# A change to a kernel

A Trainium2 kernel in raw Bass. Each change is traced through the code before it is run; then its result is given, and at the end why.

## The inputs

From the reference program:

~~~python
D_MODEL = 1024
BATCH = 1
SEQ = 512
DEPTH = 1
CTX_LEN = 256
GRID_W = 64
CHUNK = 64
EPS = 1e-6
GLA_HEADS = 4
GLA_DK = 64
GLA_DV = 128
GLA_INNER = GLA_HEADS * GLA_DV
GLA_RANK = 16
GLA_GATE_NORM = 16.0
SSD_HEADS = 8
SSD_P = 64
SSD_N = 64
SSD_GROUPS = 2
SSD_INNER = SSD_HEADS * SSD_P
SSD_CONV_DIM = SSD_INNER + 2 * SSD_GROUPS * SSD_N
CONV_K = 3
D_MIX = GLA_INNER + SSD_INNER
D_FF = -(-8 * D_MODEL // (3 * 256)) * 256
PROJ_SIZES = (GLA_HEADS * GLA_DK, GLA_HEADS * GLA_DK, GLA_INNER, GLA_INNER, 2 * GLA_RANK,
              SSD_INNER, SSD_CONV_DIM, 2 * SSD_HEADS)
D_IN_PROJ = sum(PROJ_SIZES)
PROJ_SPLITS = tuple(int(s) for s in np.cumsum(PROJ_SIZES)[:-1])
DEPTH_2 = 2
N_BRANCH = 4
BRANCH_WIDTH = 256
HEAD_DIM = 64
N_HEADS = BRANCH_WIDTH // HEAD_DIM
MLA_Q_RANK = 256
MLA_KV_RANK = 128
MLA_NOPE_DIM = 64
MLA_ROPE_DIM = 32
MLA_V_DIM = BRANCH_WIDTH // N_HEADS
ROPE_BASE = 10000.0
CONV_CH = BRANCH_WIDTH
CONV_WIDTH = 31
FORGET_BIAS_INIT = 3.0
TOP_K = 2
def setup_inputs(seed=0):
    out = dict(first_inputs(seed))
    for name, value in second_inputs(seed + 1).items():
        if name != "x":
            out[name + "_2"] = value
    return out
def setup_inputs(seed=0):
    import zlib
    import numpy as np
    out = dict(_drawn_inputs(seed))
    spreads = {}
    factors = {'conv_b': 4.02,
     'gla_bg_f': 2.769,
     'gla_bg_b': 2.969,
     'b_gate_2': 8.0,
     'b_forget_2': 56.232,
     'mla_q_norm_2': 8.0,
     'mla_kv_norm_2': 8.0,
     'conv_b_2': 6.546,
     'conv_ln_g_2': 7.291,
     'conv_ln_b_2': 8.0,
     'b_router_group_2': 4.623,
     'b_router_expert_2': 6.121}
    for name, (base, spread) in spreads.items():
        noise = np.random.default_rng([zlib.crc32(name.encode()), seed]).standard_normal(out[name].shape)
        drawn = base * np.exp(spread * noise) if base else spread * noise
        out[name] = jnp.asarray(drawn.astype(out[name].dtype))
    for name, factor in factors.items():
        out[name] = (out[name] * factor).astype(out[name].dtype)
    return out
~~~

## The kernel

This version passes the check below. Parts that the changes do not touch are left out, as marked.

~~~python
from contextlib import ExitStack, contextmanager
import numpy as np
import concourse.bass as bass
from concourse import mybir
F32 = mybir.dt.float32
F32R = mybir.dt.float32r
I32 = mybir.dt.int32
U32 = mybir.dt.uint32
ALU = mybir.AluOpType
ACT = mybir.ActivationFunctionType
AX = mybir.AxisListType
P = 128
D = 1024
KD = D // P
LAT, CTX = 512, 256
# ... lines 16 to 32 left out
H2 = 4
# ... lines 34 to 36 left out
CW = 31
# ... lines 38 to 53 left out
def build(nc, t):
    with ExitStack() as ctx:
# ... lines 56 to 61 left out
        def S(name):
            table = ring_sems if name in RING else layer_sems if inside["now"] else block_sems
            if name not in table:
                spare = [s for n, s in block_sems.items() if n not in taken] if table is layer_sems else []
                if spare:
                    n = next(n for n in block_sems if n not in taken)
                    taken.add(n)
                    table[name] = block_sems[n]
                else:
                    table[name] = ctx.enter_context(nc.semaphore(name if table is not layer_sems else "layer_" + name))
            return table[name]
# ... lines 73 to 83 left out
        ps = ctx.enter_context(nc.psum_tensor("banks", [P, 8, HB], F32))
# ... lines 85 to 93 left out
        ident_r = sb("ident", [P, P], F32R)
        ident = ident_r[:, :].bitcast(F32)
# ... lines 96 to 153 left out
        def hi_cols(s, row, c0, w):
            r = 4 * (s % 2) + 2 * row + c0 // CTX
# ... lines 156 to 165 left out
        def split_lo(dve, n, q, s):
            dve.wait_ge(S("unit_hi"), s[0] + 1)
            nc.vector.tensor_tensor(unit_of(ring_r, n, q), unit_of(ring, n, q), hi_unit(s[1]).bitcast(F32), ALU.subtract).then_inc(S("unit_lo"), 1)
# ... lines 169 to 171 left out
        def parts_lo(dve, name, hi, src, lo, at=0):
            for i, (h, x, l) in enumerate(zip(hi, src, lo)):
                dve.wait_ge(S(name + "_hi"), at + i + 1)
                nc.vector.tensor_tensor(l, x, h.bitcast(F32), ALU.subtract).then_inc(S(name + "_lo"), 1)
# ... lines 176 to 190 left out
        def A_r(at, *shape):
            return cut(at, *shape, of=arena_r)[0]
# ... lines 193 to 267 left out
        up_x_all = A_r(18432, KD, LAT)
        up_x_hi = [A_r(18432 + LAT * k, LAT) for k in range(KD)]
        hT_lat = [hT[:, k, 0:LAT] for k in range(KD)]
        hT_lo = [hT_r[:, k, 0:LAT] for k in range(KD)]
        hid_hi = A_r(13312, 2, LAT)
        hid_lo = A_r(2048, FT, LAT)
# ... lines 274 to 276 left out
        def consts_pool(pool):
            g = nc.gpsimd
            ident, causal = A(24000, P), A(24128, P)
            for dst, v in ((ident, 0.0), (u_le, 1.0), (u_ge, 1.0), (u_lt, 1.0), (n_ge, -1.0), (ones, 1.0),
# ... lines 281 to 286 left out
            tri(ident, 1, ALU.not_equal, 1.0)
# ... lines 288 to 293 left out
            for m, m_r in ((ident, ident_r), (causal, causal_r)):
# ... lines 295 to 308 left out
        def mod_act(act):
# ... lines 310 to 320 left out
            for u in range(MOD_UNITS):
# ... lines 322 to 332 left out
                if u == 3 + NT:
                    nc.scalar.activation(stat[:, 8:8 + NT], stat[:, 0:NT], ACT.Sqrt, bias=eps_a[:, :], scale=1.0 / D).then_inc(S("pre_rms"), 1)
        def mod_pe(pe):
            pe.sem_inc(S("chunk_free"), SLOTS)
            pe.wait_ge(S("cond_in"), 48)
            nc.tensor.transpose(ps[:, 5, 0:64], mod_tmp[0:64, :], ident[0:64, 0:64]).then_inc(S("cond_acc"), 1)
# ... lines 339 to 362 left out
            nc.tensor.transpose(ps[:, 7, 0:38], gain_tmp[0:38, :], ident[0:38, 0:38])
            nc.tensor.transpose(ps[:, 7, 64:118], convw_tmp[0:54, :], ident[0:54, 0:54]).then_inc(S("cols_acc"), 1)
        def mod_dve(dve):
# ... lines 366 to 369 left out
            V.tensor_tensor(c_parts[:, :, 2:4], c_silu, c_parts[:, :, 0:2].bitcast(F32), ALU.subtract).then_inc(S("cond_lo"), 1)
            V.tensor_copy(bias_c, ps[:, 5, 16:64])
            V.tensor_tensor(pair_sum[0:4, :], ident[0:4, 0:2], ident[0:4, 2:4], ALU.add)
            dve.drain()
            dve.sem_inc(S("mod_col"), 2)
            by_cond = mod_c.rearrange("p (r c) -> p c r", r=2)
            def low(u, h):
                dve.wait_ge(S("mod_hi"), 2 * u + h + 1)
                V.tensor_tensor(mod_half(ring_r, u, h), mod_half(ring, u, h), mod_hi[h].bitcast(F32), ALU.subtract).then_inc(S("mod_lo"), 1)
# ... lines 379 to 383 left out
            def columns(u):
                dve.wait_ge(S("mod_turn"), u + 1)
                V.tensor_tensor(by_cond[:, 4 * u:4 * u + 4, :], ps[:, 4 + u % 2, 0:8].rearrange("p (c r) -> p c r", r=2),
                                bias_c[:, 4 * u:4 * u + 4][:, :, None].to_broadcast([P, 4, 2]), ALU.add).then_inc(S("mod_col"), 1)
# ... lines 388 to 410 left out
        def post_diag_act(act):
            for k in range(2 * KD):
                last = nc.scalar.activation(post_diag[:, k, :], ident[:, :], ACT.Copy, scale=post_c[:, k:k + 1])
# ... lines 414 to 423 left out
        def rms_act(act, name, rows, junk):
            n = len(rows)
            for i, row in enumerate(rows):
                nc.scalar.activation(junk, row, ACT.Square, accum_out=stat[:, i:i + 1])
                act.drain()
            nc.scalar.activation(stat[:, 8:8 + n], stat[:, 0:n], ACT.Sqrt, bias=eps_a[:, :], scale=1.0 / D).then_inc(S(name + "_rms"), 1)
        def rms_dve(dve, name, rows, dst, head, at, count):
# ... lines 431 to 436 left out
            for i, row in list(enumerate(rows))[at:at + count]:
                V.tensor_scalar(dst[:, i, :], row, stat[:, 16 + i:17 + i], None, ALU.mult).then_inc(S(name + "_hat"), 1)
        def turn_pe(pe, name, src, tiles, need, bank0=0, nk=KD, nb=2):
# ... lines 440 to 442 left out
            for k in range(nk):
                for t0 in range(0, tiles, 4):
                    if g >= nb:
                        pe.wait_ge(S(name + "_free"), g - nb + 1)
                    for i in range(t0, min(t0 + 4, tiles)):
                        last = nc.tensor.transpose(ps[:, bank0 + g % nb, (i - t0) * P:(i - t0 + 1) * P],
                                                   src[:, i, k * P:(k + 1) * P], ident[:, :])
# ... lines 450 to 459 left out
        def x_turn_pe(pe, name, need, i, bank):
            pe.wait_ge(S(need), i + 1)
            for k in range(KD):
                last = nc.tensor.transpose(ps[:, bank + k // 4, (k % 4) * P:(k % 4 + 1) * P], x_res[:, i, k * P:(k + 1) * P], ident[:, :])
# ... lines 464 to 467 left out
        def modulated(chunk):
            def write(k, t0, w, src):
                r = 48 if t0 >= LT else 0
                return nc.scalar.activation(hT[:, k, t0 * P:t0 * P + w], src, ACT.Identity,
                                            scale=cols[:, r + 8 * (chunk + 1) + k:r + 8 * (chunk + 1) + k + 1],
# ... lines 473 to 481 left out
        xh_lat = [A_r(10240 + LAT * k, LAT) for k in range(4)] + [A_r(LAT * k, LAT) for k in range(4)]
        xh_ctx = [A_r(8192 + CTX * k, CTX) for k in range(KD)]
# ... lines 484 to 486 left out
        def wu_hi(u):
            return A_r((6144 if u < 16 else 21124) + 2 * HB * (u % 2), 2, HB)
# ... lines 489 to 502 left out
        def proj_lo_dve(dve, u):
            dve.wait_ge(S("proj_hi"), u + 1)
            nc.vector.tensor_tensor(wu_of(ring_r, u), wu_of(ring, u), wu_hi(u)[:, :, 0:wu_width(u)].bitcast(F32), ALU.subtract).then_inc(S("proj_lo"), 1)
        def x_parts_dve(dve):
            V = nc.vector
            for k in range(KD):
# ... lines 509 to 512 left out
                for h, (s0, sw) in zip(xh[k], strips):
                    last = V.tensor_tensor(hT_r[:, k, s0:s0 + sw], hT[:, k, s0:s0 + sw], h.bitcast(F32), ALU.subtract)
# ... lines 515 to 524 left out
        def proj_pe(pe):
# ... lines 526 to 528 left out
            def small_step():
                pe.wait_ge(S("gate_in"), 8 * 16)
                pe.wait_ge(S("proj_free"), 14)
                for i in range(NT):
                    last = mm(ps[:, 7, 16 * i:16 * (i + 1)], [(dt_t[:, tok_of(i)], ident[0:2 * GR, GR:2 * GR]), (ones[0:1, :], dt_b[0:1, :])])
# ... lines 534 to 577 left out
        def proj_act(act):
            A_ = nc.scalar.activation
            nc.scalar.preload_act_table_set(EXP_LN)
            def dt_logs():
# ... lines 582 to 585 left out
                A_(sp_t1[:, 0:96], sp_t1[:, 0:96], ACT.Exp, scale=-1.0)
# ... lines 587 to 589 left out
            def logit_logs(j):
# ... lines 591 to 595 left out
                A_(sp_t1, sp_t1, ACT.Exp, scale=-1.0)
# ... lines 597 to 659 left out
        def proj_dve(dve):
# ... lines 661 to 686 left out
            def logit_out(j):
                dve.wait_ge(S("logit_log"), j + 1)
                V.scalar_tensor_tensor(g_log[:, j, :], ps[:, 6 + j % 2, :], 0.0, sp_t2, ALU.min, ALU.subtract).then_inc(S("logit_free"), 1)
# ... lines 690 to 703 left out
        def proj_dt_dve(dve):
# ... lines 705 to 717 left out
            V.tensor_tensor(sp_t2[:, 96:192], sp_t1[:, 0:96], sp_t2[:, 96:192], ALU.subtract)
# ... lines 719 to 723 left out
            V.scalar_tensor_tensor(dt_a, dt_sp, -1.0, a_neg[:, None, :].to_broadcast([P, NT, 16]), ALU.mult, ALU.mult)
        SCAN = [(0, 4), (0, 5), (0, 0), (0, 1), (0, 2), (0, 3), (1, 5), (1, 4), (1, 3), (1, 2), (1, 1), (1, 0)]
        up_to = (u_le, u_ge)
        def ssd_prep_pe(pe):
            for i in range(NT):
# ... lines 729 to 731 left out
                for k in range(4):
                    nc.tensor.transpose(ps[:, b, k * P:(k + 1) * P], xbc[:, k, tok_of(i)], ident[:, :])
                nc.tensor.transpose(ps[:, b + 1, 0:P], xbc[:, 4, tok_of(i)], ident[:, :]).then_inc(S("xb_acc"), 1)
# ... lines 735 to 751 left out
        def ssd_prep_dve(dve):
            V = nc.vector
            V.memset(s_cz, 0.0)
            V.tensor_tensor(s_gt, u_ge[:, :], ident[:, :], ALU.subtract)
# ... lines 756 to 759 left out
        def heads(v, n, w):
            return v[:, :, None].to_broadcast([P, n, w])
        past_of = (s_gt, u_lt[:, :])
        def scan_pe(pe):
# ... lines 764 to 783 left out
            for n, (d, i) in enumerate(SCAN):
# ... lines 785 to 788 left out
                if lat:
                    for j in range(2):
                        nc.tensor.transpose(ps[:, 7, j * P:(j + 1) * P], g_k[:, j * P:(j + 1) * P], ident[:, :])
                        last = nc.tensor.transpose(ps[:, 7, 256 + j * P:256 + (j + 1) * P], g_q[:, j * P:(j + 1) * P], ident[:, :])
# ... lines 793 to 823 left out
        def scan_act(act):
# ... lines 825 to 828 left out
            for n, (d, i) in enumerate(SCAN):
# ... lines 830 to 835 left out
                A_(g_half, ps[:, 0, 256:512], ACT.Copy, scale=0.5)
                A_(g_ecol, ps[:, 7, 0:2], ACT.Exp, scale=0.5 / GATE_NORM).then_inc(S("gla_half"), 1)
# ... lines 838 to 845 left out
                A_(g_eq, g_dist, ACT.Exp, scale=1.0 / GATE_NORM)
                A_(g_ek, g_dist, ACT.Exp, scale=-1.0 / GATE_NORM).then_inc(S("gla_exp"), 1)
# ... lines 848 to 858 left out
                if n + 1 < len(SCAN) and SCAN[n + 1][1] < LT:
                    d, i = SCAN[n + 1]
                    for h in range(SH):
                        last = A_(s_au[:, h, :], up_to[d][:, :], ACT.Copy, scale=dt_a[:, i, SH * d + h:SH * d + h + 1])
                    last.then_inc(S("ssd_au"), 1)
        def scan_dve(dve):
# ... lines 865 to 867 left out
            for n, (d, i) in enumerate(SCAN):
# ... lines 869 to 887 left out
                V.tensor_tensor(g_dist, ps[:, 0, 0:256], g_half, ALU.subtract).then_inc(S("gla_dist"), 1)
# ... lines 889 to 891 left out
                V.tensor_tensor(s_sm[:, 24:32], s_sm[:, 8:16], s_sm[:, 0:8], ALU.subtract).then_inc(S("ssd_wd"), 1)
# ... lines 893 to 901 left out
                if lat:
                    V.tensor_tensor(s_xdt.rearrange("p (h k) -> p h k", h=SH), xs, heads(dt, SH, 64), ALU.mult)
                    V.tensor_tensor(s_scm, s_sc[:, i, :, :], up_to[d][:, None, :].to_broadcast([P, SG, P]), ALU.mult)
                    dve.drain()
                if lat:
                    dve.wait_ge(S("ssd_l"), m)
                    for g in range(SG):
                        last = V.tensor_tensor(s_w[:, 4 * g:4 * (g + 1), :], s_l[:, 4 * g:4 * (g + 1), :],
                                               s_scm[:, g:g + 1, :].to_broadcast([P, 4, P]), ALU.mult)
                    last.then_inc(S("ssd_w"), 1)
                    dve.wait_ge(S("gla_att"), m)
                    V.tensor_tensor(g_att, ps[:, 0, :].rearrange("p (h k) -> p h k", h=GH),
                                    up_to[d][:, None, :].to_broadcast([P, GH, P]), ALU.mult).then_inc(S("gla_attm"), 1)
# ... lines 915 to 926 left out
                for g in range(SG):
                    r = slice(64 * g, 64 * (g + 1))
                    st = s_st[r, :].rearrange("p (h k) -> p h k", h=4)
                    V.tensor_tensor(st, st, s_sm[r, 32 + 4 * g:36 + 4 * g][:, :, None].to_broadcast([64, 4, 64]), ALU.mult)
# ... lines 931 to 945 left out
        def merge_pool(pool):
            g = nc.gpsimd
            pool.wait_ge(S("merge_in"), 32)
            for i in range(LT):
                g.tensor_tensor(v3(r_silu[:, i, :], GV), v3(r_silu[:, i, :], GV), norm_rows[:, None, 0:128].to_broadcast([P, GH, GV]), ALU.mult).then_inc(S("merge_r"), 1)
# ... lines 951 to 979 left out
        def merge_act(act):
            A_ = nc.scalar.activation
            def rooted(i):
# ... lines 983 to 988 left out
                A_(mstat[:, 24 + 6 * i:28 + 6 * i], mstat[:, 6 * i:6 * i + 4], ACT.Sqrt, bias=eps_a[:, :], scale=1.0 / GV)
                A_(mstat[:, 28 + 6 * i:30 + 6 * i], mstat[:, 6 * i + 4:6 * i + 6], ACT.Sqrt, bias=eps_a[:, :], scale=1.0 / 256).then_inc(S("merge_rms"), 1)
# ... lines 991 to 1006 left out
        def out_pe(pe):
            def turned(i):
                pe.wait_ge(S("merged"), i + 1)
                for k in range(KD):
                    last = nc.tensor.transpose(ps[:, 2 * i + k // 4, (k % 4) * P:(k % 4 + 1) * P], o_mix[:, i, k * P:(k + 1) * P], ident[:, :])
# ... lines 1012 to 1019 left out
            def hat_turned(i):
                pe.wait_ge(S("ffn_hat"), i + 1)
                for k in range(KD):
                    last = nc.tensor.transpose(ps[:, 2 * i + k // 4, (k % 4) * P:(k % 4 + 1) * P], xf_hat[:, i, k * P:(k + 1) * P], ident[:, :])
                    if k % 4 == 3:
                        last.then_inc(S("ffn_turn_acc"), 1)
            pe.sem_inc(S("unit_used"), 2)
# ... lines 1027 to 1045 left out
        def post_root(act, name, i):
            nc.scalar.activation(stat[:, 40 + i:41 + i], stat[:, 36 + i:37 + i], ACT.Identity, bias=eps_a[:, :], scale=1.0 / D)
            act.drain()
            nc.scalar.activation(stat[:, 8 + i:9 + i], stat[:, 32 + i:33 + i], ACT.Sqrt, bias=stat[:, 40 + i:41 + i], scale=1.0 / D).then_inc(S(name + "_rms"), 1)
# ... lines 1050 to 1058 left out
        def out_act(act):
            def modulated_tile(i):
                for k in range(KD):
                    if k % 4 == 0:
                        act.wait_ge(S("ffn_turn_acc"), 2 * i + k // 4 + 1)
                    last = nc.scalar.activation(hT[:, k, tok_of(i)], ps[:, 2 * i + k // 4, (k % 4) * P:(k % 4 + 1) * P], ACT.Identity,
                                                scale=cols[:, 32 + k:33 + k], bias=cols[:, 24 + k:25 + k])
                    if k % 4 == 3:
                        last.then_inc(S("ffn_turn_free"), 1)
            for i in range(LT):
# ... lines 1069 to 1077 left out
                nc.scalar.activation(stat[:, 20 + i:21 + i], stat[:, i:i + 1], ACT.Sqrt, bias=eps_a[:, :], scale=1.0 / D).then_inc(S("ffn_rms"), 1)
# ... lines 1079 to 1083 left out
        def out_dve(dve):
# ... lines 1085 to 1090 left out
            def parts(i):
                for b in range(2):
# ... lines 1093 to 1096 left out
                    V.tensor_tensor(hT_r[:, at, tok_of(i)], hT[:, at, tok_of(i)], up_x_all[:, at, tok_of(i)].bitcast(F32), ALU.subtract).then_inc(S("up_x_lo"), 1)
# ... lines 1098 to 1150 left out
        def up_dve(dve):
            dve.sem_inc(S("ffn_free"), 4)
# ... lines 1153 to 1188 left out
        def down_dve(dve):
            V = nc.vector
            for k in range(FT):
                dve.wait_ge(S("unit_hi"), U_DN + k + 1)
                V.tensor_tensor(hid_lo[:, k, :], hid[:, k, :], hid_hi[:, k % 2, :].bitcast(F32), ALU.subtract)
                V.tensor_tensor(down_unit(ring_r, k), down_unit(ring, k), hi_unit(k).bitcast(F32), ALU.subtract)
# ... lines 1195 to 1210 left out
                if i >= 2:
                    x_turn_act(act, "down_turn", i - 2, 2 * (i - 2))
            for i in (LT - 2, LT - 1):
                x_turn_act(act, "down_turn", i, 2 * i)
        yT = A(0, 4, 2, LAT)
        ln_row = A(4096, 2, D)
        z0 = A(6144, LT, 420)
        cq_t = A(7824, 2, LAT)
        ckv_t = A(8848, LAT)
        q_raw = A(9360, LT, H2, MD)
        k_raw = A(10896, LT, H2, MD)
        v_mla = A(12432, LT, H2, P)
        mq_t = A(14480, H2, LAT)
        mk_t = A(16528, H2, LAT)
        rope_t = A(18576, 4, 256)
        mla_p = A(19600, 2, LAT)
        mla_pt = [A(20624, LT, LAT), A(22672, LT, LAT)]
        rows_tmp = A(24720, P)
        s_q = A(6144, H2, LAT)
        s_k = A(8192, 2, LAT)
        s_v = A(9216, LT, H2, P)
        f_q = A(11264, H2, LAT)
        f_k = A(13312, 2, LAT)
        f_v = A(14336, LT, H2, P)
        hp = A(16384, 2, LAT + CW - 1)
        c_acc = A(5120, 2, LAT)
        c_sig = A(18492, 2, LAT)
        c_sq = c_sig
        c_rs = A(16384, LAT)
# ... lines 1240 to 1246 stand in the diff
        px_hi = [A_r(1024 + LAT * k, LAT) for k in range(4)] + [A_r(19516 + LAT * k, LAT) for k in range(4)]
        px_lo = [A_r(3072 + LAT * k, LAT) for k in range(2)] + [A_r(20540 + LAT * k, LAT) for k in range(2, KD)]
        gx_hi = [A_r(20480 + LAT * k, LAT) for k in range(KD)]
        w_br = A(6144, 4, 2, D)
        merged = A(14336, KD, LAT)
        mg_hi = A_r(6144, KD, LAT)
        mg_lo = A_r(14336, KD, LAT)
        gate_s = A(18432, 2, LAT)
        yT_lo = A_r(0, 4, 2, LAT)
        yb_hi = A_r(19456, 2, LAT)
        wb_hi = A_r(4096, 2, HB)
        w_br_lo = A_r(6144, 4, 2, D)
        w_rt = A(10240, KD, 36)
        b_rt = A(10528, 2)
        lgT = A(10532, LAT)
        lg = A(6468, LT, 36)
        gp8 = A(11044, LT, 8)
        over_t = A(11080, MORE, NE)
        past_t = A(11300, 2 * LT, MORE)
        wo_hi = A_r(20480, 4, 2, HB)
        gmx = A(6644, LT, 8)
        gix = A(6676, LT * 8).bitcast(U32).rearrange("p (a b) -> p a b", a=LT)
        emx = A(6708, LT, 8)
        eix = A(6740, LT * 8).bitcast(U32).rearrange("p (a b) -> p a b", a=LT)
        gex = A(6772, LT, 4)
        gohm = A(6788, LT, 4)
        gsel = A(6804, LT, 4, 8)
        ing = A(6932, LT, 8)
        grp_p = A(6964, LT)
# ... lines 1276 to 1307 left out
        xt_hi = A_r(10440, 2, KD, CAP)
# ... lines 1309 to 1312 left out
        ht_hi = A_r(12040, 2, 2, CAP)
        ht_lo = A_r(24136, 2, 2, CAP)
        dn_hi = A_r(0, 2, D)
# ... lines 1316 to 1328 left out
        f_bias = sb("f_bias", [P, H2])
        f_log = sb("f_log", [P, LT, H2])
        f_tmp = sb("f_tmp", [P, LT, H2])
# ... lines 1332 to 1347 left out
        def yb_open_pool(pool):
            for c in range(2):
                nc.gpsimd.dma_start(y_rows[2 * LAT:2 * LAT + 1, 0:P], ident[0:1, :]).then_inc(S(f"yb_out{c}"), 16)
                pool.wait_ge(S(f"yb_out{c}"), 16)
        def rope_act(act):
# ... lines 1353 to 1357 left out
            nc.scalar.activation(rope[:, 0, :, :], ang[:, 1, :, :], ACT.Sin, scale=-1.0, bias=half_pi[:, :])
        def rope_pe(pe):
            pe.wait_ge(S("pos_float"), 1)
            nc.tensor.transpose(ps[:, 6, 0:LT], pos_f[:, :], ident[0:LT, 0:LT]).then_inc(S("pos_acc"), 1)
        def rope_dve(dve):
# ... lines 1363 to 1380 left out
            for part in (6.28125, 1.935005187988281e-3, 3.019915981956753e-7):
                V.scalar_tensor_tensor(a, n, -part, a, ALU.mult, ALU.add)
# ... lines 1383 to 1388 left out
        def layer_const_act(act, lay, j):
# ... lines 1390 to 1394 left out
            else:
                act.dma_start(f_bias[:, :], at_layer("b_forget_2", lay).broadcast_to([P, H2])).then_inc(S("rows_in"), 16)
# ... lines 1397 to 1407 left out
        def mla_pe(pe, R):
# ... lines 1409 to 1412 left out
            def z0_turned(i):
# ... lines 1414 to 1416 left out
                for k in range(3):
                    last = nc.tensor.transpose(ps[:, i % 2, k * P:(k + 1) * P], z0[:, i, k * P:(k + 1) * P], ident[:, :])
# ... lines 1419 to 1425 left out
            def qk_turned(i):
# ... lines 1427 to 1429 left out
                for h in range(H2):
                    last = nc.tensor.transpose(ps[0:MD, 6, h * P:(h + 1) * P], q_raw[:, i, h, :], ident[:, :])
# ... lines 1432 to 1435 left out
                for h in range(H2):
                    last = nc.tensor.transpose(ps[0:MD, 7, h * P:(h + 1) * P], k_raw[:, i, h, :], ident[:, :])
                last.then_inc(S("mqk_acc"), 1)
            pe.sem_inc(S("unit_used"), 2)
# ... lines 1440 to 1442 left out
            nc.tensor.transpose(ps[:, 7, 0:103], rows_tmp[0:103, :], ident[0:103, 0:103]).then_inc(S("c2_acc"), 1)
# ... lines 1444 to 1461 left out
        def mla_act(act, lay):
            A_ = nc.scalar.activation
            def z0_root(i):
                act.wait_ge(S("z0_acc"), i + 1)
                z = ps[:, 4 + i % 2, :]
                A_(mla_p[:, 0, 0:256], z[:, 0:256], ACT.Square, scale=1.0 / 16, accum_out=stat[:, 2 * i:2 * i + 1])
                A_(mla_p[:, 1, 0:128], z[:, 256:384], ACT.Square, scale=128 ** -0.5, accum_out=stat[:, 2 * i + 1:2 * i + 2])
# ... lines 1469 to 1471 left out
            def latent(i):
                act.wait_ge(S("z0_turn_acc"), i + 1)
                for k in range(3):
                    dst = (cq_t[:, k, :] if k < 2 else ckv_t)[:, tok_of(i)]
                    last = A_(dst, ps[:, i % 2, k * P:(k + 1) * P], ACT.Identity, scale=c2[:, k:k + 1])
                last.then_inc(S("z0_turn_free"), 1)
            def heads_out(i):
                act.wait_ge(S("uq_acc"), 2 * i + 1)
                A_(q_raw[:, i, :, :], ps[:, 2, 0:384].rearrange("p (h d) -> p h d", h=H2), ACT.Copy).then_inc(S("uq_out"), 1)
                act.wait_ge(S("uq_acc"), 2 * i + 2)
                kv = ps[:, 3, :].rearrange("p (h d) -> p h d", h=H2)
# ... lines 1483 to 1510 left out
        def mla_dve(dve):
            V = nc.vector
            k_tmp = mla_p[:, 1, 256:512].rearrange("p (i j n) -> p i j n", i=LT, j=4)
            q_tmp = rope_t.rearrange("p j (i h n) -> p i j h n", i=LT, h=H2)
# ... lines 1515 to 1521 left out
            def k_rope(i):
# ... lines 1523 to 1528 left out
                t = [x[:, None, :].to_broadcast([P, H2, RD]) for x in t]
                V.tensor_tensor(k_raw[:, i, :, 64:80], t[0], t[1], ALU.subtract)
                V.tensor_tensor(k_raw[:, i, :, 80:96], t[2], t[3], ALU.add)
            def q_rope(i):
                dve.wait_ge(S("uq_out"), 2 * i + 1)
                cos, sin = (rope[:, j, i, None, :].to_broadcast([P, H2, RD]) for j in range(2))
# ... lines 1535 to 1539 left out
                V.tensor_tensor(q1, t[0], t[1], ALU.subtract)
# ... lines 1541 to 1560 left out
            V.tensor_tensor(f_log[:, :, :], z0[:, :, 416:420], f_bias[:, None, :].to_broadcast([P, LT, H2]), ALU.add).then_inc(S("f_biased"), 1)
# ... lines 1562 to 1566 left out
        def forget_act(act):
# ... lines 1568 to 1571 left out
            A_(f_tmp[:, :, :], f_tmp[:, :, :], ACT.Exp, scale=-1.0)
            act.drain()
            A_(stat[:, 32:48], f_tmp[:, :, :].rearrange("p a b -> p (a b)"), ACT.Ln, bias=one_c[:, :]).then_inc(S("f_ln"), 1)
        def forget_dve(dve):
            V = nc.vector
            dve.wait_ge(S("f_ln"), 1)
            ft = f_tmp[:, :, :].rearrange("p a b -> p (a b)")
            fl = f_log[:, :, :].rearrange("p a b -> p (a b)")
            u, v = stat[:, 48:64], stat[:, 16:32]
            V.tensor_scalar(u, ft, 1.0, None, ALU.add)
            V.tensor_tensor(v, ft, ft, ALU.mult)
            dve.drain()
            V.tensor_scalar(u, u, -1.0, 1e-30, ALU.add, ALU.max)
            V.tensor_tensor(v, ft, v, ALU.subtract)
            dve.drain()
            V.reciprocal(u, u)
            dve.drain()
            V.tensor_tensor(u, u, ft, ALU.mult)
            dve.drain()
            V.tensor_tensor(u, u, stat[:, 32:48], ALU.mult)
            dve.drain()
            V.tensor_tensor(u, u, v, ALU.max)
            dve.drain()
            V.scalar_tensor_tensor(fl, fl, 0.0, u, ALU.min, ALU.subtract)
        UNITS = H2 * LT
        def soft_pe(pe, nm, q, k, v, p, pt, row=None):
            def scores(u):
                h, i = divmod(u, LT)
                w = (i + 1) * P
                if u >= 2:
                    pe.wait_ge(S(nm + "_exp"), u - 1)
# ... lines 1603 to 1610 stand in the diff
                for j in range(LT):
                    last = nc.tensor.matmul(ps[:, 4 + h // 2, j * P:LAT], v[:, j, h, :], pt[h % 2][:, j, j * P:LAT],
                                            start=(h % 2 == 0 and j == 0), stop=(h % 2 == 1 and j == LT - 1))
                last.then_inc(S(nm + "_pv"), 1)
            scores(0)
            for u in range(UNITS + 1):
                if u + 1 < UNITS:
                    scores(u + 1)
                if not u:
                    continue
                n = u - 1
                h, i = divmod(n, LT)
                if n >= 2:
                    pe.wait_ge(S(nm + "_ptc"), n - 1)
                pe.wait_ge(S(nm + "_pn"), n + 1)
                for j in range(i + 1):
                    last = nc.tensor.transpose(ps[:, 2 + n % 2, j * P:(j + 1) * P], p[:, n % 2, j * P:(j + 1) * P], ident[:, :])
                last.then_inc(S(nm + "_tr"), 1)
                if i == 1 and h:
                    values(h - 1)
            values(H2 - 1)
        def soft_act(act, nm, p, pt, scale, branch, joint):
            def turned(u):
                h, i = divmod(u, LT)
                act.wait_ge(S(nm + "_tr"), u + 1)
                if h >= 2:
                    act.wait_ge(S(nm + "_pv"), h - 1)
                nc.scalar.activation(pt[h % 2][:, 0:i + 1, tok_of(i)], ps[:, 2 + u % 2, 0:(i + 1) * P].rearrange("p (a b) -> p a b", b=P),
                                     ACT.Copy).then_inc(S(nm + "_ptc"), 1)
            for u in range(UNITS + 2):
                if u < UNITS:
# ... lines 1642 to 1646 left out
                    nc.scalar.activation(p[:, c, 0:w], ps[:, c, 0:w], ACT.Exp, scale=scale, bias=stat[:, c:c + 1],
# ... lines 1648 to 1656 left out
        def soft_dve(dve, nm, p, scale, joint):
            V = nc.vector
            for u in range(UNITS + 1):
                c = u % 2
                if u < UNITS:
# ... lines 1662 to 1664 left out
                    V.tensor_scalar(stat[:, c:c + 1], stat[:, 4 + c:5 + c], -scale, None, ALU.mult).then_inc(S(nm + "_max"), 1)
# ... lines 1666 to 1717 left out
        def pj_act(act, R):
# ... lines 1719 to 1726 left out
            def qk_tiles(q, k):
                nonlocal g
                for j in range(4):
                    act.wait_ge(S("pj_acc"), g + 1)
                    b = g % 8
                    if j < 2:
                        for e in range(2):
                            r = slice(64 * e, 64 * (e + 1))
                            A_(q[r, 2 * j + e, :], ps[r, b, :], ACT.Copy, scale=0.125)
                    else:
                        A_(k[:, j - 2, :], ps[:, b, :], ACT.Copy)
                    done()
                    g += 1
            for j in (2, 3, 0, 1):
                act.wait_ge(S("pj_acc"), g + 1)
                if j >= 2:
                    A_(c_sig[:, j - 2, :], ps[:, g % 8, :], ACT.Sigmoid)
                else:
                    A_(hp[:, j, CW - 1:], ps[:, g % 8, :], ACT.Copy)
                done()
                g += 1
            act.drain().then_inc(S("cv_in"), 1)
            unit_run(1, 3, split)
            qk_tiles(s_q, s_k)
            unit_run(2, 3, split)
            for i in range(LT):
                act.wait_ge(S("pj_acc"), g + 1)
                vv = ps[:, g % 8, :].rearrange("p (s h d) -> p s h d", s=2, h=H2)
                for s, dst in enumerate((s_v, f_v)):
                    for e in range(2):
                        A_(dst[:, i, e::2, 64 * e:64 * (e + 1)], vv[:, s, e::2, :], ACT.Copy)
                done()
                g += 1
            unit_run(3, 3, split)
            qk_tiles(f_q, f_k)
        def pj_dve(dve):
# ... lines 1763 to 1769 stand in the diff
            dve.wait_ge(S("cv_in"), 1)
            nc.vector.tensor_tensor(hp[:, :, CW - 1:], hp[:, :, CW - 1:], c_sig, ALU.mult)
# ... lines 1772 to 1780 stand in the diff
                for k in range(2):
                    col = c2[:, 35 + 2 * w + k:36 + 2 * w + k]
                    if w == 0:
                        V.tensor_scalar(c_acc[:, k, :], hp[:, k, 0:LAT], col, c2[:, 97 + k:98 + k], ALU.mult, ALU.add)
                    else:
                        V.scalar_tensor_tensor(c_acc[:, k, :], hp[:, k, w:w + LAT], col, c_acc[:, k, :], ALU.mult, ALU.add)
                dve.drain()
        def pj_pool(pool):
# ... lines 1789 to 1800 stand in the diff
            mm(ps[:, 7, :], [(ones[:, :], c_sq[:, k, :]) for k in range(2)]).then_inc(S("cv_var"), 1)
        def conv_centre_dve(dve):
            V = nc.vector
            dve.wait_ge(S("cv_mean"), 1)
            for k in range(2):
                V.scalar_tensor_tensor(c_acc[:, k, :], ps[:, 7, :], -1.0 / 256, c_acc[:, k, :], ALU.mult, ALU.add)
            dve.drain()
            V.tensor_tensor(c_sq, c_acc, c_acc, ALU.mult).then_inc(S("cv_sq"), 1)
        def conv_root_act(act):
            act.wait_ge(S("cv_var"), 1)
            nc.scalar.activation(c_rs, ps[:, 7, :], ACT.Ln, bias=eps_b[:, :], scale=1.0 / 256)
            act.drain()
            nc.scalar.activation(c_rs, c_rs, ACT.Exp, scale=-0.5).then_inc(S("cv_std"), 1)
        def conv_hat_dve(dve):
            dve.wait_ge(S("cv_std"), 1)
            nc.vector.tensor_tensor(c_acc, c_acc, c_rs[:, None, :].to_broadcast([P, 2, LAT]), ALU.mult).then_inc(S("glu_hat"), 1)
        def conv_silu_act(act):
            act.wait_ge(S("glu_hat"), 1)
            for k in range(2):
                nc.scalar.activation(yT[:, 2, k, :], c_acc[:, k, :], ACT.Silu, scale=c2[:, 99 + k:100 + k],
                                     bias=c2[:, 101 + k:102 + k])
            act.drain()
        def fsum_pe(pe):
            for i in range(LT):
                last = mm(ps[0:H2, 7, tok_of(i)], [(f_log[:, j, :], (ones if j < i else u_le)[:, :]) for j in range(i + 1)])
# ... lines 1826 to 1835 stand in the diff
        def sb_pe(pe):
            def logits(u):
                h, k, q0 = sb_unit(u)
                if u >= 2:
                    pe.wait_ge(S("sb_zc"), u - 1)
                nc.tensor.matmul(ps[:, u % 2, q0:LAT], s_k[:, h // 2, tok_of(k)], s_q[:, h, q0:LAT], start=True, stop=True).then_inc(S("sb_z"), 1)
            def values(u):
                h, k, q0 = sb_unit(u)
                pe.wait_ge(S("sb_a"), u + 1)
                cuts = [(q0, q0 + P), (q0 + P, LAT)] if h % 2 == 0 and k < LT - 1 else [(q0, LAT)]
                for n, (a, b) in enumerate(cuts):
                    last = nc.tensor.matmul(ps[:, 4 + h // 2, a:b], s_v[:, k, h, :], sb_a[:, k, a:b],
                                            start=(h % 2 == 0 and k == LT - 1), stop=(h % 2 == 1 and k == 0))
                last.then_inc(S("sb_pv"), 1)
            logits(0)
            for u in range(UNITS):
                h, k, q0 = sb_unit(u)
                if u + 1 < UNITS:
                    logits(u + 1)
                if u == 0:
                    fsum_pe(pe)
                pe.wait_ge(S("sb_sp"), u + 1)
                if u >= 2:
                    pe.wait_ge(S("sb_log"), u - 1)
                b = 2 + u % 2
                last = nc.tensor.matmul(ps[:, b, q0:LAT], n_ge[:, :], sb_sp[:, k, q0:LAT], start=True, stop=(k == LT - 1))
                for j in range(k + 1, LT):
                    last = nc.tensor.matmul(ps[:, b, j * P:LAT], nones[:, :], sb_sp[:, j, j * P:LAT], start=False, stop=(j == LT - 1))
                last.then_inc(S("sb_acc"), 1)
                if u == MEAN_AT:
# ... lines 1866 to 1872 left out
        def sb_act(act):
            A_ = nc.scalar.activation
            nc.scalar.preload_act_table_set(EXP_LN)
            for u in range(UNITS + 2):
                if u < UNITS:
# ... lines 1878 to 1883 left out
                    if u >= LT:
                        act.wait_ge(S("sb_pv"), u - LT + 1)
                    A_(sb_a[:, k, q0:LAT], ps[:, u % 2, q0:LAT], ACT.Copy).then_inc(S("sb_zc"), 1)
                    act.drain()
                    A_(tt, tt, ACT.Exp, scale=-1.0)
                    act.drain()
                    A_(tt, tt, ACT.Ln, bias=one_c[:, :]).then_inc(S("sb_ln"), 1)
                if u >= 2:
                    h, k, q0 = sb_unit(u - 2)
                    act.wait_ge(S("sb_log"), u - 1)
                    A_(sb_a[:, k, q0:LAT], sb_a[:, k, q0:LAT], ACT.Exp).then_inc(S("sb_exp"), 1)
                if u == 1:
                    fsum_act(act)
                if u == ROOT_AT:
                    conv_root_act(act)
            for r in range(2):
                act.wait_ge(S("sb_pv"), (2 * r + 2) * LT)
                A_(yT[:, 1, r, :], ps[:, 4 + r, :], ACT.Copy)
        def sb_dve(dve):
            V = nc.vector
            for u in range(UNITS + 2):
                if u < UNITS:
                    h, k, q0 = sb_unit(u)
                    dve.wait_ge(S("sb_ln"), u + 1)
                    if h:
                        dve.wait_ge(S("sb_acc"), LT * h)
                    V.scalar_tensor_tensor(sb_sp[:, k, q0:LAT], sb_a[:, k, q0:LAT], 0.0, sb_t[:, u % 2, q0:LAT], ALU.max, ALU.add)
                    dve.drain()
                    V.tensor_tensor(sb_sp[:, k, q0:q0 + P], sb_sp[:, k, q0:q0 + P], u_lt[:, :], ALU.mult)
# ... lines 1913 to 1921 stand in the diff
                    conv_hat_dve(dve)
                if u and u <= UNITS:
                    h, k, q0 = sb_unit(u - 1)
                    dve.wait_ge(S("sb_acc"), u)
                    V.tensor_tensor(sb_a[:, k, q0:LAT], sb_a[:, k, q0:LAT], ps[:, 2 + (u - 1) % 2, q0:LAT], ALU.add).then_inc(S("sb_log"), 1)
                if u >= 2:
                    h, k, q0 = sb_unit(u - 2)
                    dve.wait_ge(S("sb_exp"), u - 1)
                    V.tensor_tensor(sb_a[:, k, q0:q0 + P], sb_a[:, k, q0:q0 + P], u_lt[:, :], ALU.mult).then_inc(S("sb_a"), 1)
        def gate_sp(sp, lay, R):
            w = at_layer("w_in_2", lay).rearrange("a (k p) n -> p (a k) n", p=P)
            for j in range(8):
                n, c0 = N_GT + j, 2468 + j * HB
                load(sp, n, R, [(slot(n)[:, 0:4, :], w[:, 0:4, c0:c0 + HB]), (slot(n)[:, 4:8, :], w[:, 4:8, c0:c0 + HB])])
            wo = at_layer("w_o_2", lay).rearrange("a (k p) n -> p (a k) n", p=P)
            for j in range(2):
                n, c0 = N_WO + j, j * HB
                load(sp, n, R, [(slot(n)[:, 0:4, :], wo[:, 0:4, c0:c0 + HB]), (slot(n)[:, 4:8, :], wo[:, 4:8, c0:c0 + HB])])
        def gate_pe(pe, R):
            for j in range(8):
                br, half = divmod(j, 2)
                n = N_GT + j
                for q in range(4):
                    if j == 0:
                        pe.wait_ge(S("gx_lo"), 2 * q + 2)
                    pe.wait_ge(S("unit_lo"), U_GT + 4 * j + q + 1)
                    for d in range(4):
                        g = 4 * j + d
                        if q == 0 and j:
                            pe.wait_ge(S("gt_free"), g - 3)
# ... lines 1952 to 2044 left out
        def gate_dve(dve):
# ... lines 2046 to 2054 left out
            def branch_parts(j):
                if j % 2 == 0:
                    dve.wait_ge(S("br_hi"), branch_at(j))
                    V.tensor_tensor(yT_lo[:, j // 2, :, :], yT[:, j // 2, :, :], yb_hi.bitcast(F32), ALU.subtract).then_inc(S("br_lo"), 1)
                dve.wait_ge(S("br_hi"), branch_at(j) + 1)
                V.tensor_tensor(wb_cols(w_br_lo, j), wb_cols(w_br, j), wb_hi.bitcast(F32), ALU.subtract).then_inc(S("br_lo"), 1)
# ... lines 2061 to 2075 left out
            for q in range(4):
                dve.wait_ge(S("unit_hi"), U_GT + 36 + q + 1)
                V.tensor_tensor(wo_unit(ring_r, q), wo_unit(ring, q), wo_hi[:, q, :, :].bitcast(F32), ALU.subtract).then_inc(S("unit_lo"), 1)
# ... lines 2079 to 2112 left out
        def ln_tile(dve, which, i):
# ... lines 2114 to 2119 left out
            V.scalar_tensor_tensor(x, x, mv[:, i, 0:1], ln_row[:, 0, :], ALU.subtract, ALU.mult)
# ... lines 2121 to 2148 left out
        def route_pe(pe):
            def turn_tile(i):
# ... lines 2151 to 2154 left out
                for k in range(KD):
                    last = nc.tensor.transpose(ps[:, 2 * (i % 2) + k // 4, (k % 4) * P:(k % 4 + 1) * P], x_res[:, i, k * P:(k + 1) * P], ident[:, :])
# ... lines 2157 to 2162 left out
            def back(i):
                pe.wait_ge(S("lg_bias"), i + 1)
                return nc.tensor.transpose(ps[:, 4, 64 * i:64 * i + 36], lgT[0:36, tok_of(i)], ident[0:36, 0:36])
# ... lines 2166 to 2188 left out
        def route_dve(dve):
# ... lines 2190 to 2208 left out
            V.tensor_tensor(gex, lg[:, :, 0:4], gmx[:, :, 0:1].to_broadcast([P, LT, 4]), ALU.subtract).then_inc(S("lg_shift"), 1)
# ... lines 2210 to 2215 left out
            V.tensor_tensor(gohm, iota[:, None, 0:4].to_broadcast([P, LT, 4]), gidx[:, :, None].to_broadcast([P, LT, 4]), ALU.is_equal)
            dr()
            V.tensor_tensor(gsel, lg[:, :, 4:36].rearrange("p t (g e) -> p t g e", g=GROUPS),
                            gohm[:, :, :, None].to_broadcast([P, LT, GROUPS, PER_GROUP]), ALU.mult)
# ... lines 2220 to 2227 left out
            V.tensor_tensor(e_w[:, 1, :], emx[:, :, 1], emx[:, :, 0], ALU.subtract).then_inc(S("e_diff"), 1)
# ... lines 2229 to 2238 left out
            for j in range(2):
                V.tensor_tensor(oh[:, j, :, :], iota[:, None, 0:NE].to_broadcast([P, LT, NE]), eid[:, j, :][:, :, None].to_broadcast([P, LT, NE]), ALU.is_equal)
# ... lines 2241 to 2248 left out
            V.tensor_tensor(over_t, cnt[:, None, :].to_broadcast([P, MORE, NE]), past[:, 0, :][:, :, None].to_broadcast([P, MORE, NE]), ALU.is_gt)
# ... lines 2250 to 2254 left out
            V.tensor_tensor(over_at, over_end, over_n, ALU.subtract)
            ohf = oh.rearrange("p j t e -> p j (t e)")
            tf = rt_t.rearrange("p (j t) e -> p j (t e)", j=2)
            V.tensor_tensor(tf, ohf, rank.rearrange("p t e -> p (t e)")[:, None, :].to_broadcast([P, 2, LT * NE]), ALU.mult)
# ... lines 2259 to 2261 left out
            V.tensor_tensor(rt_t, oh.rearrange("p j t e -> p (j t) e"), over_at[:, None, :].to_broadcast([P, 2 * LT, NE]), ALU.mult)
            dr()
            V.tensor_reduce(o_, rt_t, AX.X, ALU.add)
            V.tensor_tensor(past_t, r_[:, :, None].to_broadcast([P, 2 * LT, MORE]), past[:, 1, :][:, None, :].to_broadcast([P, 2 * LT, MORE]), ALU.is_gt)
# ... lines 2266 to 2274 left out
            V.tensor_tensor(o_, o_, ef, ALU.subtract)
# ... lines 2276 to 2280 left out
            V.tensor_tensor(bl_oh, iota[:, None, 0:XBLK].to_broadcast([P, 2 * LT, XBLK]), b_[:, :, None].to_broadcast([P, 2 * LT, XBLK]), ALU.is_equal)
            dve.wait_ge(S("slots_in"), 1)
            V.tensor_tensor(pl_oh, slot_rank[:, None, :].to_broadcast([P, 2 * LT, CAP]), r_[:, :, None].to_broadcast([P, 2 * LT, CAP]), ALU.is_equal)
            dr()
            V.tensor_tensor(bl_oh, bl_oh, tok_f[:, :, None].to_broadcast([P, 2 * LT, XBLK]), ALU.mult)
            dr().then_inc(S("placed"), 1)
            V.tensor_tensor(ove_t, over_end[:, None, :].to_broadcast([P, OVER, NE]), iota[:, 0:OVER][:, :, None].to_broadcast([P, OVER, NE]), ALU.is_le)
# ... lines 2288 to 2337 left out
        def experts_sp(sp, lay, R):
# ... lines 2339 to 2369 left out
            with sp.If(n_over > 0):
                sp.wait_ge(S("chunk_free"), N_B + B_CHUNKS + SLOTS + SLOTS * R)
                sp.sem_inc(S("ov_dn"), 1)
# ... lines 2373 to 2378 left out
                sp.sem_inc(S("ov_end"), 1)
            sp.wait_ge(S(f"comb_in{LT - 1}"), 16 * lay + 16)
            sp.sem_inc(S("clearing"), 1)
# ... lines 2382 to 2393 left out
        def experts_pe(pe, lay, R):
            def turn_rows(c):
                for k in range(KD):
                    last = nc.tensor.transpose(ps[:, k // 4, (k % 4) * CAP:(k % 4 + 1) * CAP], xg[:, c, 2 * P * (k // 2) + k % 2:2 * P * (k // 2 + 1):2], ident[0:CAP, 0:CAP])
# ... lines 2398 to 2401 left out
            def turn_hidden(c):
                for f in range(2):
                    last = nc.tensor.transpose(ps[:, 6, f * CAP:(f + 1) * CAP], e_h[:, c, f * P:(f + 1) * P], ident[0:CAP, 0:CAP])
# ... lines 2405 to 2485 left out
        def experts_act(act, lay, R):
# ... lines 2487 to 2521 left out
            def first():
                act.sem_inc(S("ex_yb"), 1)
# ... lines 2524 to 2550 left out
            with overflows(act):
                act.sem_inc(S("ov_xt"), 1)
                act.sem_inc(S("ov_yb"), 1)
# ... lines 2554 to 2572 left out
        def experts_dve(dve, lay):
            V = nc.vector
            def turned_lo(c):
                two = lambda x: x[:, c, :, :].rearrange("p (a k) n -> p a (k n)", a=2)
                return V.tensor_tensor(two(xt_lo), ps[:, 0:2, 0:4 * CAP], two(xt_hi).bitcast(F32), ALU.subtract)
            def weights_lo(n, h):
                return V.tensor_tensor(half_of(ring_r, n, h), half_of(ring, n, h), ew_half(h).bitcast(F32), ALU.subtract)
            def hidden(c):
                return V.tensor_tensor(e_h[:, c, :], e_sil[:, c, :], ps[0:CAP, 2 + c, EF:2 * EF], ALU.mult)
            def down_lo(n, hi=dn_hi):
                return V.tensor_tensor(dn_rows(ring_r, n), dn_rows(ring, n), hi.bitcast(F32), ALU.subtract)
            def hidden_lo(c):
                flat_ = lambda x: x[:, c, :, :].rearrange("p a n -> p (a n)")
                return V.tensor_tensor(flat_(ht_lo), ps[:, 6, 0:2 * CAP], flat_(ht_hi).bitcast(F32), ALU.subtract)
# ... lines 2587 to 2601 left out
            def first():
# ... lines 2603 to 2605 left out
                for j in range(2):
                    for i in range(LT):
                        V.tensor_scalar(e_diag[:, j * LT + i, :], ident[:, :], e_w[:, j, i:i + 1], None, ALU.mult)
# ... lines 2609 to 2642 left out
        def experts_pool(pool, lay, done):
# ... lines 2644 to 2676 left out
            with overflows(pool):
                before = pool.value_load(go_i[0:1, 1:2], min_val=0, max_val=LAYERS - 1) * (16 * OVER)
                pool.wait_ge(S("yb_out0"), yb_done(NE, 0, lay))
                pool.sem_inc(S("ov_free"), 1)
                pool.wait_ge(S("ex_tx"), NE)
                with pool.Fori(0, OVER, 1) as k:
                    pool.wait_ge(S("ov_xt"), k + 1)
                    pool.sem_inc(S("clearing"), 1)
                    rows(k + NE, 0).then_inc(S("ov_in"), 16)
                    pool.wait_ge(S("ov_in"), before + 16 * k + 16)
                    pool.sem_inc(S("ov_x"), 1)
# ... lines 2688 to 2690 left out
                    pool.sem_inc(S("ov_free"), 1)
# ... lines 2692 to 2702 left out
        def clear(pool, sems):
            pool.sem_inc(S("clearing"), 1)
# ... lines 2705 to 2729 left out
        def _(pe):
# ... lines 2731 to 2749 left out
            with in_layer("pe"):
                for lay in layers("pe"):
# ... lines 2752 to 2760 left out
                    soft_pe(pe, "fox", lambda h, i: f_q[:, h, tok_of(i)], lambda h, w: f_k[:, h // 2, 0:w], f_v, fox_p, fox_pt, f_row)
# ... lines 2762 to 2769 left out
        def _(act):
# ... lines 2771 to 2791 left out
            act.sem_inc(S("out_done"), 1)
# ... lines 2793 to 2909 left out
~~~

## The check

Each version is built for the chip and then run in the instruction-level simulator with its race detector on. The run must end, and the outputs must be finite and agree with the reference within bounds. A version can fail by a data race, a semaphore race, a deadlock, NaN or inf, wrong values, a read of memory that it has not written, or a refusal by the build. The simulator fills memory that was never written with NaN and refuses most reads of bytes that still belong to an earlier tile.

## Change 1, to the kernel above

~~~diff
--- before.py
+++ after.py
@@ -1240,7 +1240,9 @@
         sb_sp = A(19600, LT, LAT)
         sb_t = A(21648, 2, LAT)
         sb_a = A(22672, LT, LAT)
-        f_row = [A_r(4096, LAT), A_r(17468, LAT)]
+        F_LOW = 32
+        F_ROWS = F_LOW + H2
+        f_row = A_r(17468, LAT)
         f_pick = A_r(4608, H2, P)
         fox_p = A(16384, 2, LAT)
         fox_pt = [A(6144, LT, LAT), A(8192, LT, LAT)]
@@ -1603,8 +1605,7 @@
                 out = ps[:, u % 2, 0:w]
                 nc.tensor.matmul(out, q(h, i), k(h, w), start=True, stop=False)
                 if row is not None:
-                    for part in row:
-                        nc.tensor.matmul(out, f_pick[0:H2, h, :], part[0:H2, 0:w], start=False, stop=False)
+                    nc.tensor.matmul(out, f_pick[0:F_ROWS, h, :], row[0:F_ROWS, 0:w], start=False, stop=False)
                 nc.tensor.matmul(ps[:, u % 2, w - P:w], ident_r[:, :], causal_r[:, :], start=False, stop=True).then_inc(S(nm + "_acc"), 1)
             def values(h):
                 pe.wait_ge(S(nm + "_ptc"), LT * (h + 1))
@@ -1763,7 +1764,8 @@
             split = pj_split_dve(dve)
             def split_and_tap(c, q):
                 split(c, q)
-                conv_taps(dve, tap_at(c, q), tap_at(c, q) + 2)
+                n = 4 * c + q - 5
+                conv_taps(dve, tap_at(n), tap_at(n + 1))
             parts_lo(dve, "px", px_hi[2:], hT_lat[2:], px_lo[2:], 2)
             unit_run(0, 3, split)
             dve.wait_ge(S("pj_zero"), 1)
@@ -1772,9 +1774,8 @@
             dve.drain()
             for c in range(1, 4):
                 unit_run(c, 3, split_and_tap)
-        def tap_at(c, q):
-            return 2 * (4 * c + q - 5)
-        TAPS_PJ = 2 * (4 * 4 - 5)
+        def tap_at(n):
+            return 3 * n - max(0, n - 9)
         def conv_taps(dve, a, b):
             V = nc.vector
             for w in range(a, min(b, CW)):
@@ -1789,12 +1790,15 @@
             for m in (s_q, s_v, f_q, f_v):
                 nc.gpsimd.memset(m, 0.0)
             nc.gpsimd.memset(hp[:, :, 0:CW - 1], 0.0)
-            nc.gpsimd.tensor_copy(f_pick[0:H2, :, :], ident[0:H2, 0:H2, None].to_broadcast([H2, H2, P]))
+            nc.gpsimd.tensor_copy(f_pick[0:F_ROWS, :, :], ident[0:F_ROWS, 0:H2, None].to_broadcast([F_ROWS, H2, P]))
+            pool.drain()
+            nc.gpsimd.tensor_copy(f_row[0:F_ROWS, :], s_q[0:F_ROWS, 0, :])
+            pool.drain()
+            nc.gpsimd.tensor_copy(f_pick[F_LOW:F_ROWS, :, :], ident[F_LOW:F_ROWS, F_LOW:F_ROWS, None].to_broadcast([H2, H2, P]))
             pool.drain().then_inc(S("pj_zero"), 1)
         SQ_AT, HAT_AT, MEAN_AT, VAR_AT, ROOT_AT = 11, 15, 9, 12, 13
         def conv_mean_pe(pe):
             pe.wait_ge(S("f_row_out"), 2)
-            pe.wait_ge(S("cv_full"), 1)
             mm(ps[:, 7, :], [(ones[:, :], c_acc[:, k, :]) for k in range(2)]).then_inc(S("cv_mean"), 1)
         def conv_var_pe(pe):
             pe.wait_ge(S("cv_sq"), 1)
@@ -1826,10 +1830,10 @@
             last.then_inc(S("fsum_acc"), 1)
         def fsum_act(act):
             act.wait_ge(S("fsum_acc"), 1)
-            nc.scalar.activation(f_row[0][0:H2, :], ps[0:H2, 7, :], ACT.Copy, scale=-1.0).then_inc(S("f_row_out"), 1)
+            nc.scalar.activation(f_row[0:H2, :], ps[0:H2, 7, :], ACT.Copy, scale=-1.0).then_inc(S("f_row_out"), 1)
         def fsum_dve(dve):
             dve.wait_ge(S("f_row_out"), 1)
-            nc.vector.scalar_tensor_tensor(f_row[1][0:H2, :], ps[0:H2, 7, :], -1.0, f_row[0][0:H2, :].bitcast(F32), ALU.mult, ALU.subtract).then_inc(S("f_row_out"), 1)
+            nc.vector.scalar_tensor_tensor(f_row[F_LOW:F_ROWS, :], ps[0:H2, 7, :], -1.0, f_row[0:H2, :].bitcast(F32), ALU.mult, ALU.subtract).then_inc(S("f_row_out"), 1)
         def sb_unit(u):
             h, j = divmod(u, LT)
             return h, LT - 1 - j, (LT - 1 - j) * P
@@ -1913,9 +1917,6 @@
                     dve.drain().then_inc(S("sb_sp"), 1)
                 if u == 2:
                     fsum_dve(dve)
-                conv_taps(dve, TAPS_PJ + u, TAPS_PJ + u + 1)
-                if u == CW - TAPS_PJ - 1:
-                    dve.sem_inc(S("cv_full"), 1)
                 if u == SQ_AT:
                     conv_centre_dve(dve)
                 if u == HAT_AT:
~~~

### Trace

1. The hunks, in diff order.
- Layout: `f_row` becomes one tile at words 17468..17980. The tile at 4096 goes. `F_LOW = 32`, `F_ROWS = 36`.
- `soft_pe`: two K=4 matmuls per score tile become one K=36 matmul on `f_pick[0:36, h, :]` and `row[0:36, 0:w]`, in bank `u % 2`.
- `split_and_tap` and `tap_at`: new tap schedule over `c_acc`, `hp` and `c2`. `TAPS_PJ` goes.
- `pj_pool`: `f_pick` fill over 36 partitions, a zero copy into `f_row`, a second `f_pick` fill on partitions 32..35, two more drains.
- `conv_mean_pe`: the wait on `cv_full` goes.
- `fsum_act` and `fsum_dve`: the high part goes to rows 0..3, the low part to rows 32..35, from bank 7.
- `sb_dve`: the late taps and the `cv_full` increment go.

2. Space. `hp` is 2 x (512 + 30) = 1084 words from 16384, so it ends at 17468, where `f_row` starts. `c_sig` starts at 18492. `fox_p` is 16384..17408. `f_pick` is 4608..5120 and `c_acc` 5120..6144. No live neighbour in the projection, sb or fox phases touches 17468..17980 by the printed layout: `px_hi` starts at 19516 and `sb_sp` at 19600. Nothing grows.

3. The zero copy writes `f_row` much earlier than before. Does it hit a tile still in use? `mk_t = A(16528, H2, LAT)` spans 16528..18576, so words 17468..17980 are its heads 1 and 2. The caller's wait before `pj_pool` is left out. The old code already clears `f_v` (14336..16384) in the same loop, and `mq_t` spans 14480..16528 with head 3 at 16016..16528. That clear needs score matmuls of the last MLA head to be over, and those matmuls also take the last head of `mk_t`. The copy comes later on the same Pool queue, so the ordering that protects `f_v` protects it too.

4. Pool against Pool. `s_q` is cleared, then `pool.drain()`, then `tensor_copy(f_row[0:F_ROWS, :], s_q[0:F_ROWS, 0, :])`. The source is zero on all 36 partitions, same partitions in and out. The Trainium skill warns that consecutive Pool instructions do not order the Q7 cores against each other; here each core reads only its own partitions, and a drain stands between. The rewrite of `f_pick[32:36]` follows the first fill by two drains. `pj_zero` is raised on the last drain, after all of it.

5. Contents of `f_pick`. The first fill takes `ident[0:36, 0:4]`: rows 0..3 pick head h, rows 4..35 are zero. The second takes `ident[32:36, 32:36]`, a 4x4 identity, so row 32+h picks head h. Shapes are [36, 4, 128] and [4, 4, 128]. Pool touches only SBUF.

6. Can ACT write `s_q` while Pool copies from it? ACT's `A_(q[r, 2 * j + e, :], ...)` writes the rows just cleared, so the passing version needs ACT behind the clear; the signal that follows the clear in `pj_pool` is `pj_zero`, which now also follows the copy. ACT's exact wait line is left out. That ordering covers the read as well.

7. `fsum_dve` writes partitions 32..35 from inputs at partition 0. Legality: 32 is a quadrant start, and the Trainium skill's hold model lets an output start in another quadrant than the inputs. Its hang rule needs two SBUF tensor inputs in different quadrants; here one input is PSUM `ps[0:H2, 7, :]` and one is SBUF `f_row[0:H2, :]`. One PSUM input is allowed. The output is F32R, as before. This operand is legal.

8. Order on `f_row`. Pool zeros rows 0..35 before `pj_zero`; DVE waits `pj_zero` in `pj_dve` before its taps, so its later low write is ordered. ACT's high write at sb `u == 1` is far behind its `s_q` writes of step 6. `f_row_out` goes 0, 1 by ACT, 2 by DVE, which waited for 1. PE waits for 2 in `conv_mean_pe` during sb, before fox on the same queue, so the zero rows 4..31, written by Pool, are visible to it through DVE. No row of the K=36 operand is unwritten.

9. Value of the merged matmul: for head h it adds row h plus row 32+h, the same high and low parts as before; the other 34 products are 0 times finite values. Partition bases match at 0 for both operands. Accumulation stays between `start=True` and the causal matmul with `stop=True`. The result is the same sum in another order.

10. Tap counts. The old last call had to end at `TAPS_PJ = 22`, so n = 10 at c = 3, q = 3, with sb taking 22..30. The body of `unit_run` is left out; the old start n = 0 means the unit after (1, 0), since n = -1 would have given w = -2 and a negative slice in the passing code too. New values: `tap_at(0)=0`, `tap_at(1)=3`, `tap_at(9)=27`, `tap_at(10)=30-1=29`, `tap_at(11)=33-2=31`. Adjacent calls share their ends, with n = 0..8 taking three taps and n = 9, 10 taking two. The total is 31 = `CW`, each w once, w = 0 first as the initialising `tensor_scalar`. The last tap takes `hp[:, k, 30:542]`, inside the row.

11. Each tap reads the `c_acc` of the one before. `conv_taps` ends every w with `dve.drain()`, so three taps in a call are ordered as two were. The product `hp * c_sig` is followed by the drain kept in context.

12. Does removing `cv_full` unorder PE's read of `c_acc`? `conv_mean_pe` still has `pe.wait_ge(S("f_row_out"), 2)`. The second increment comes from `fsum_dve` at sb `u == 2`, after every projection tap on DVE, and the last tap ended in a drain. So the taps are complete before the increment. Bank 7 is also free then, since both its readers have signalled. `conv_centre_dve` waits `cv_mean` as before, at `SQ_AT = 11` against `MEAN_AT = 9`. Nothing printed waits on `cv_full` any more.

13. Later reuse: `c_rs` at 16384..16896 overwrites `hp` only after conv; its writer waits `cv_var`, which follows the DVE work. `merged` (14336..18432) belongs to the gate phase, after fox. `f_row` lives where its low half already lived through fox.

14. Weighing: no fault is found. The riskiest new access is Pool's early zero write of `f_row` over old `mk_t` words; the protection that the `f_v` clear already needs over `mq_t` head 3 closes it, with the wait itself unprinted. The tap split closes at exactly 31, and `f_row_out` at 2 covers the removed wait. The version is expected to pass.

Verdict before the run: it passes the check (chance of passing: 85 in 100).

### Result

The version passed the check. It also gave the right result on a Trainium2 chip.

## Why change 1 passed

A near version failed with a data race:

~~~text
RaceCondition: Serialization hazard (Pool instruction with Q7 core 2 reading SBUF partitions 32-47 then Pool instruction with Q7 core 0 reading SBUF partitions 32-47): the earlier instruction is Pool instruction #61 and engine Pool is only synchronized with Pool instructions through #60 when the current instruction issues; two Q7 cores both reading, or both writing, the same 16 SBUF partitions at the same time can corrupt data and hang the Pool engine (seen on trn2 hardware). Make the Pool engine wait for the earlier instruction's completion before it issues the current one.
Earlier instruction:
[cut]
~~~

From that version to this one:

~~~diff
--- before.py
+++ after.py
@@ -1794,4 +1794,5 @@
             pool.drain()
             nc.gpsimd.tensor_copy(f_row[0:F_ROWS, :], s_q[0:F_ROWS, 0, :])
+            pool.drain()
             nc.gpsimd.tensor_copy(f_pick[F_LOW:F_ROWS, :, :], ident[F_LOW:F_ROWS, F_LOW:F_ROWS, None].to_broadcast([H2, H2, P]))
             pool.drain().then_inc(S("pj_zero"), 1)
~~~

The easiest place to break is the Pool sequence in `pj_pool`. `nc.gpsimd.tensor_copy(f_row[0:F_ROWS, :], s_q[0:F_ROWS, 0, :])` starts at partition 0 and covers 36 partitions, so Q7 core 2 handles partitions 32..35. The next copy reads `ident[F_LOW:F_ROWS, F_LOW:F_ROWS, None]`, whose operand starts at partition 32. Cores are counted from that start, so core 0 handles the same partitions. The two copies share no bytes, yet two cores would be on one group of 16 partitions together.

The `pool.drain()` between the copies makes Pool finish the first before the second issues. The near version differs only by lacking it. Its message names core 2 and then core 0, both reading partitions 32-47, with Pool synchronized only through #60. Instruction #61 is likely the `f_row` copy; the message does not print its text. The deciding rule comes from the message: two Q7 cores must not read, or write, the same 16 partitions at once.

The other risks close in the code. `tap_at` runs 0 to 31 without a gap, and the wait for `f_row_out` at 2 follows every tap on DVE, which replaces `cv_full`.

The trace in hindsight. One statement is wrong, without effect: step 2 says that `px_hi` starts at 19516, but that is only its second half; its first four strips start at 1024 and end at 3072, also clear of `f_row`. No other false step was found. Step 4 came nearest to the deciding place: it counted the drains between the two `f_pick` fills, but did not ask which core serves partitions 32..35 in the `f_row` copy (core 2) and in the copy that starts at 32 (core 0). The deciding drain was therefore present in its count without its reason, and step 14 ranked the early write over `mk_t` as riskiest instead.

Recounted: `hp` ends at 17468, `tap_at` gives 27, 29 and 31 at 9, 10 and 11, and 34 products are zero. Steps 3, 6 and 10 rested partly on left-out lines (the wait before `pj_pool`, ACT's wait, the body of `unit_run`); the pass settles those doubts for the simulator, and the chip gave the right result.

To carry over. When a change adds a Pool instruction whose operands start at another partition than its Pool neighbour's, count the Q7 cores from each operand's start. If different cores land on the same 16 partitions, look for a drain or wait between the two, even when both only read or touch different tiles.
